# A change to a kernel

A Trainium2 kernel in raw Bass. Each change is traced through the code before it is run; then its result is given, and at the end why.

## The inputs

From the reference program:

~~~python
D_MODEL = 1024
BATCH = 1
SEQ = 256
DEPTH = 2
GRID_W = 64
N_FOURIER_GROUPS = 4
FOURIER_GROUP_DIM = D_MODEL // N_FOURIER_GROUPS
N_HEADS = 16
HEAD_DIM = D_MODEL // N_HEADS
WIN_H_MAX = 8
WIN_W = 16
D_FF_DENSE = 2816
N_EXPERTS = 8
TOP_K = 2
D_FF_EXPERT = 3584
MOE_BLOCK = 256
RMS_EPS = 1e-6
N_EVEN = (DEPTH + 1) // 2
N_ODD = DEPTH // 2
kernel_name = "hybrid_fnet_natten_moe_encoder"
_drawn_inputs = setup_inputs
def setup_inputs(seed: int = 0) -> dict:
    key = jax.random.key(seed)
    ks = jax.random.split(key, 20)
    def w(k, shape, fan_in):
        return jax.random.normal(k, shape, jnp.float32) * (fan_in ** -0.5)
    return {
        "x": jax.random.normal(ks[0], (BATCH, SEQ, D_MODEL), jnp.float32),
        "norm_mix": 1.0 + 0.02 * jax.random.normal(ks[1], (DEPTH, D_MODEL), jnp.float32),
        "norm_ffn": 1.0 + 0.02 * jax.random.normal(ks[2], (DEPTH, D_MODEL), jnp.float32),
        "fourier_w_in": w(ks[3], (N_EVEN, D_MODEL, D_MODEL), D_MODEL),
        "fourier_w_out": w(ks[4], (N_EVEN, D_MODEL, D_MODEL), D_MODEL),
        "nat_w_qkv": w(ks[5], (N_ODD, D_MODEL, 3 * D_MODEL), D_MODEL),
        "nat_rpb": 0.1 * jax.random.normal(ks[6], (N_ODD, N_HEADS, 2 * WIN_H_MAX - 1, 2 * WIN_W - 1), jnp.float32),
        "nat_w_o": w(ks[7], (N_ODD, D_MODEL, D_MODEL), D_MODEL),
        "ffn_w_gate": w(ks[8], (N_EVEN, D_MODEL, D_FF_DENSE), D_MODEL),
        "ffn_w_up": w(ks[9], (N_EVEN, D_MODEL, D_FF_DENSE), D_MODEL),
        "ffn_w_down": w(ks[10], (N_EVEN, D_FF_DENSE, D_MODEL), D_FF_DENSE),
        "router_w": w(ks[11], (N_ODD, D_MODEL, N_EXPERTS), D_MODEL),
        "router_b": 0.01 * jax.random.normal(ks[12], (N_ODD, N_EXPERTS), jnp.float32),
        "expert_w_gate": w(ks[13], (N_ODD, N_EXPERTS, D_MODEL, D_FF_EXPERT), D_MODEL),
        "expert_w_up": w(ks[14], (N_ODD, N_EXPERTS, D_MODEL, D_FF_EXPERT), D_MODEL),
        "expert_w_down": w(ks[15], (N_ODD, N_EXPERTS, D_FF_EXPERT, D_MODEL), D_FF_EXPERT),
        "final_norm": 1.0 + 0.02 * jax.random.normal(ks[16], (D_MODEL,), jnp.float32),
    }
def setup_inputs(seed=0):
    import zlib
    import numpy as np
    out = dict(_drawn_inputs(seed))
    spreads = {}
    factors = {'router_b': 4.34, 'final_norm': 2.865}
    for name, (base, spread) in spreads.items():
        noise = np.random.default_rng([zlib.crc32(name.encode()), seed]).standard_normal(out[name].shape)
        drawn = base * np.exp(spread * noise) if base else spread * noise
        out[name] = __import__('jax').numpy.asarray(drawn.astype(out[name].dtype))
    for name, factor in factors.items():
        out[name] = (out[name] * factor).astype(out[name].dtype)
    return out
~~~

## The kernel

This version passes the check below. Parts that the changes do not touch are left out, as marked.

~~~python
import concourse.bass as bass
from concourse import mybir
from contextlib import ExitStack
import numpy as np
P = 128
D = 1024
S = 256
NB = S // P
KD = D // P
GRID = 64
ROWS = S // GRID
WIN_W = 16
WIN_H_MAX = 8
HEADS = 16
HD = D // HEADS
GROUP = 256
FF = 2816
# ... lines 18 to 20 left out
BANK = 512
PIECE = 2048
RAW = 6
# ... lines 24 to 32 stand in the diff
        tiles = PIECE // width
        v = w.rearrange("(k p) n -> p k n", p=P)
        return [(v[:, k:k + tiles, c0:c0 + width], tiles, width) for k in range(0, KD, tiles)]
    def rows(w, r0, n_rows):
# ... lines 37 to 40 left out
    widths = [BANK] * (FF // BANK) + ([FF % BANK] if FF % BANK else [])
# ... lines 42 to 69 left out
EXPERT, AT = expert_pieces()
PER_EXPERT = len(EXPERT)
assert PER_EXPERT % RAW == 0 and PER_EXPERT % SPLIT == 0
def expert_source(ewg, ewu, ewd, e, j):
    kind, c, half = EXPERT[j]
    v = {"gate": ewg, "up": ewu, "down": ewd}[kind][0].rearrange("e (k p) n -> p (e k) n", p=P)
# ... lines 76 to 83 stand in the diff
    N0 = len(dense)
    dense += [expert_source(ewg, ewu, ewd, 0, j) for j in range(SPLIT)]
    N1 = len(dense)
    def sb(name, shape, dt=f32):
        return nc.alloc_sbuf_tensor(name, shape, dt)
    raw = [sb(f"raw{i}", [P, PIECE]) for i in range(RAW)]
    w_hi = [sb(f"w_hi{i}", [P, PIECE], f32r) for i in range(SPLIT)]
    w_lo = [sb(f"w_lo{i}", [P, PIECE], f32r) for i in range(SPLIT)]
# ... lines 92 to 99 stand in the diff
    ident = sb("ident", [P, P])
    sumsq = sb("sumsq", [P, 5, NB])
    rstd = sb("rstd", [P, 5, NB])
# ... lines 103 to 105 left out
    hidT_hi = [sb(f"hidT_hi{i}", [P, BANK], f32r) for i in range(2)]
    hidT_lo = [sb(f"hidT_lo{i}", [P, BANK], f32r) for i in range(2)]
    def width_of(shape):
        return -(-4 * int(np.prod(shape[1:])) // 32) * 32
    def layout(entries, off):
        made = {}
        for name, shape, dt in entries:
# ... lines 113 to 119 stand in the diff
    attn_l = bias_l + [("qk", [P, 2, NB, BANK], f32), ("qT", [P, KD, S], f32), ("kT", [P, KD, S], f32),
                       ("v", [P, NB, D], f32), ("probT", [P, 2, NB * S], f32), ("neg_max", [P, 2, NB], f32),
                       ("p_sum", [P, NB, HEADS], f32), ("p_inv", [P, NB, HEADS], f32)]
# ... lines 123 to 130 left out
             ("g2", [P, NB], f32), ("weight", [P, NB, NE], f32), ("slot", [P, NB, 2 * NE], f32),
             ("most", [P, 1], f32), ("flag", [P, 1], i32)]
    arena_start = -(-nc.sbuf_base // 32) * 32
# ... lines 134 to 140 stand in the diff
    TY = [T[0], T[1], Y[0], Y[1]]
    GU = [G[0], G[1], U[0], U[1]]
# ... lines 143 to 145 left out
        return bk[:].rearrange("p (k s) -> p k s", k=4)
    def sem(name):
# ... lines 148 to 155 stand in the diff
    dft_hi_done, dft_lo_done, u_psum, u_hi_done, u_lo_done = (sem(n) for n in ("dft_hi_done", "dft_lo_done", "u_psum", "u_hi_done", "u_lo_done"))
    pt_psum, pt_hi_done, pt_lo_done, ft_psum, ft_hi_done, ft_lo_done, fo_psum = (sem(n) for n in (
        "pt_psum", "pt_hi_done", "pt_lo_done", "ft_psum", "ft_hi_done", "ft_lo_done", "fo_psum"))
    d_gate, d_silu, d_up, d_hid, d_hidT, d_hidT_hi, d_hidT_lo, d_down, d_added = (sem("d_" + n) for n in (
# ... lines 160 to 167 stand in the diff
        sem("e_" + n) for n in ("silu", "hid", "hidT", "hidT_hi", "hidT_lo", "selT", "selT_copy",
                                "sel", "gather", "xhi", "xlo", "yhi", "ylo", "scatter", "added"))
    moe_done, fin_done = sem("moe_done"), sem("fin_done")
    NLAST = at["wo"][-1][-1]
    DC = len(widths)
    EXPERTS = {0: (0, NE), 1: (NE, 2 * NE)}
    def piece(j, E, back=0):
        return j + 1 - back if E is None else E * PER_EXPERT + (N0 + j + 1 - back)
    def slot_of(j, E, n):
# ... lines 177 to 183 stand in the diff
    def projected(eng, first_block, c, pieces, b):
        if b < NB - 1:
            eng.wait_ge(first_block, c + 1)
        else:
            eng.wait_ge(piece_used, pieces[-1] + 1)
# ... lines 189 to 191 left out
    def _(sp):
        def load(j, E, src, tiles):
            s = slot_of(j, E, RAW)
# ... lines 195 to 204 stand in the diff
                e = E % NE if j < PER_EXPERT else (E + 1) % NE
                src, tiles, _ = expert_source(ewg, ewu, ewd, e, j % PER_EXPERT)
                load(j, E, src, tiles)
        with sp.Fori(*EXPERTS[0]) as E:
            expert_loads(E)
        sp.wait_ge(flag_done, 1)
# ... lines 211 to 219 left out
    def _(pool):
        def rstds(i):
# ... lines 222 to 224 left out
            nc.gpsimd.tensor_tensor(rstd[:, i], rstd[:, i], half_power[:], ALU.pow).then_inc(rstd_done, 1)
# ... lines 226 to 228 left out
        pool.wait_ge(a_pv, HEADS)
        for n, g in enumerate((norm_ffn[1:2, :], final_norm.rearrange("(a n) -> a n", a=1))):
            pool.dma_start(mo["gain"][:, n], g.partition_broadcast(P).rearrange("p a n -> p (a n)")).then_inc(s_gain, 16)
        pool.dma_start(mo["rw"][:], router_w[0].rearrange("(k p) n -> p k n", p=P)).then_inc(s_rout, 16)
        pool.dma_start(mo["rb"][:], router_b[0:1, :].partition_broadcast(P).rearrange("p a n -> p (a n)")).then_inc(s_rout, 16)
        pool.dma_start(mo["before"][:], before_c).then_inc(s_rout, 16)
# ... lines 235 to 245 stand in the diff
        made = [0]
        def split_hi(j, E):
# ... lines 248 to 250 left out
            if has_before(j, E, SPLIT):
                act.wait_ge(piece_used, piece(j, E, SPLIT))
            nc.scalar.activation(w_hi[w][:], raw[s][:], ACT.Copy).then_inc(hi_made, 1)
        def split_past(n):
# ... lines 255 to 283 stand in the diff
            for b in range(NB):
                projected(act, u_psum, c, at["w_in"][c], b)
                nc.scalar.activation(fo["u_hi"][:, b, BANK * c:BANK * (c + 1)], (G, U)[c][b][:], ACT.Copy,
                                     scale=rstd[:, 0, b:b + 1]).then_inc(u_hi_done, 1)
            if c == 0:
                act.wait_ge(s_dft, 16)
                nc.scalar.activation(fo["dft_hi"][:], fo["dft_raw"][:], ACT.Copy).then_inc(dft_hi_done, 1)
        for g in range(KD // 2 + 1):
            for m in (2 * g, 2 * g + 1) if g < KD // 2 else ():
                act.wait_ge(pt_psum, m + 1)
                if m >= PT:
                    act.wait_ge(ft_psum, m // 2 * 2 - PT + 2)
                nc.scalar.activation(fo["pt_hi"][:, m % PT], T[m % 2][:], ACT.Copy).then_inc(pt_hi_done, 1)
# ... lines 297 to 306 stand in the diff
                if c:
                    projected(act, d_down, c - 1, at["down"][c - 1], b)
                nc.scalar.activation(hidT_hi[b][:, :widths[c]], HT(c)[b][:, :widths[c]], ACT.Copy).then_inc(d_hidT_hi, 1)
        act.wait_ge(rstd_done, 2)
        for c in range(DC):
            w = widths[c]
            split_past(at["gate"][c][-1])
            for b in range(NB):
                projected(act, d_gate, c, at["gate"][c], b)
                if c:
                    act.wait_ge(d_hid, NB * (c - 1) + b + 1)
                nc.scalar.activation(silu_g[b][:, :w], G[b][:, :w], ACT.Silu, scale=rstd[:, 1, b:b + 1]).then_inc(d_silu, 1)
# ... lines 319 to 330 stand in the diff
            if 2 <= c < 4:
                act.wait_ge(qkT_psum, 2 * (c - 1))
            dst = att["qk"][:, c % 2, 0] if c < 4 else att["v"][:, 0, BANK * (c - 4):BANK * (c - 3)]
            nc.scalar.activation(dst, (G, U)[c % 2][0][:], ACT.Copy, scale=rstd[:, 2, 0:1]).then_inc(qkv_act, 1)
            if 1 <= c < 5:
# ... lines 336 to 338 left out
                nc.scalar.activation(dst[:, m:m + 2], two((T, Y)[(c - 1) % 2][0]), ACT.Copy).then_inc(qT_act, 1)
        for i in range(HEADS + 2):
            if i < HEADS:
# ... lines 342 to 344 left out
                for b in range(NB):
                    last = nc.scalar.activation(hid[i % 2][:, S * b:S * (b + 1)], silu_g[i % 2][:, S * b:S * (b + 1)],
                                                ACT.Exp, bias=att["neg_max"][:, i % 2, b:b + 1],
                                                accum_out=att["p_sum"][:, NB - 1 - b, i:i + 1])
                    last.then_inc(a_exp, 1)
            if 2 <= i < HEADS + 2:
                g = i - 2
                act.wait_ge(a_pT, g + 1)
                if g >= 2:
                    act.wait_ge(a_pv, g - 1)
                nc.scalar.activation(att["probT"][:, g % 2], T[g % 2][:], ACT.Copy).then_inc(a_pTcopy, 1)
# ... lines 356 to 372 stand in the diff
            act.wait_ge(e_gather, E1)
            for q in range(2):
                last = nc.scalar.activation(mo["xg_hi"][:, 4 * q:4 * q + 4], four((G, U)[q][1]), ACT.Copy)
            last.then_inc(e_xhi, 1)
        def silu(E, c):
            act.wait_ge(piece_used, piece(AT["gate", c, 1], E))
            if c != 1:
                act.wait_ge(e_hid, E * STEPS + max(c - 1, 0))
            nc.scalar.activation(silu_g[c % 2][:], G[c % 2][:], ACT.Silu).then_inc(e_silu, 1)
# ... lines 382 to 415 left out
    def _(dve):
# ... lines 417 to 426 left out
        def split_past(n):
            while made[0] < min(n + SPLIT, N1):
                split_lo(made[0], None)
                made[0] += 1
        def rest(out_, whole, hi):
            return nc.vector.tensor_tensor(out_, whole, hi.bitcast(f32), ALU.subtract)
# ... lines 433 to 440 stand in the diff
                    last = rest_scaled(act_lo[:, kk], two(STREAM[i][q])[:, k], gains[:, i, kk:kk + 1], act_hi[:, kk])
                last.then_inc(act_lo_done, 1)
        def add_projection(pieces, psum, i):
            for c in range(2):
                split_past(pieces[c][-1])
                for b in range(NB):
                    projected(dve, psum, c, pieces[c], b)
# ... lines 448 to 464 stand in the diff
            split_past(at["w_in"][c][-1])
            for b in range(NB):
                dve.wait_ge(u_hi_done, NB * c + b + 1)
                cs = slice(BANK * c, BANK * (c + 1))
                rest_scaled(fo["u_lo"][:, b, cs], (G, U)[c][b][:], rstd[:, 0, b:b + 1], fo["u_hi"][:, b, cs]).then_inc(u_lo_done, 1)
            if c == 0:
                dve.wait_ge(dft_hi_done, 1)
                rest(fo["dft_lo"][:], fo["dft_raw"][:], fo["dft_hi"][:]).then_inc(dft_lo_done, 1)
        for g in range(KD // 2 + 1):
            for m in (2 * g, 2 * g + 1) if g < KD // 2 else ():
                dve.wait_ge(pt_hi_done, m + 1)
                rest(fo["pt_lo"][:, m % PT], T[m % 2][:], fo["pt_hi"][:, m % PT]).then_inc(pt_lo_done, 1)
# ... lines 477 to 484 stand in the diff
                rest(hidT_lo[b][:, :widths[c]], HT(c)[b][:, :widths[c]], hidT_hi[b][:, :widths[c]]).then_inc(d_hidT_lo, 1)
        def add_down(c):
            for b in range(NB):
# ... lines 488 to 491 left out
                last.then_inc(d_added, 1)
        dve.wait_ge(rstd_done, 2)
        for c in range(DC):
# ... lines 495 to 499 left out
            for b in range(NB):
                dve.wait_ge(d_silu, NB * c + b + 1)
# ... lines 502 to 504 left out
                nc.vector.scalar_tensor_tensor(out=hid[b][:, :w], in0=U[b][:, :w], scalar=rstd[:, 1, b:b + 1],
                                               in1=silu_g[b][:, :w], op0=ALU.mult, op1=ALU.mult).then_inc(d_hid, 1)
# ... lines 507 to 522 stand in the diff
            projected(dve, qkv_psum, c, at["qkv"][c], 1)
            if 2 <= c < 4:
                dve.wait_ge(qkT_psum, 2 * (c - 1))
            dst = att["qk"][:, c % 2, 1] if c < 4 else att["v"][:, 1, BANK * (c - 4):BANK * (c - 3)]
            nc.vector.tensor_scalar(dst, (G, U)[c % 2][1][:], rstd[:, 2, 1:2], None, ALU.mult).then_inc(qkv_dve, 1)
            if 1 <= c < 5:
                dve.wait_ge(qkT_psum, 2 * c)
                dst = att["qT"] if c < 3 else att["kT"]
# ... lines 531 to 539 stand in the diff
            nc.vector.reciprocal(att["p_inv"][:, :, hs], att["p_sum"][:, :, hs]).then_inc(a_inv, 1)
            dve.wait_ge(a_inv, hg + 1)
            dve.wait_ge(a_pv, HEADS // 2 * (hg + 1))
# ... lines 543 to 546 left out
            last.then_inc(a_out, 1)
        for i in range(HEADS):
            if i == HEADS // 2 + 4:
                outputs(0)
            if i < HEADS:
                dve.wait_ge(a_score, i + 1)
                if i >= 2:
                    dve.wait_ge(a_exp, NB * (i - 1))
                nc.vector.scalar_tensor_tensor(out=silu_g[i % 2][:].rearrange("p (n k) -> p n k", n=NB), in0=two(G[i % 2]), scalar=float(HD) ** -0.5,
                                               in1=head_bias(i), op0=ALU.mult,
                                               op1=ALU.add).then_inc(a_biased, 1)
                dve.wait_ge(a_biased, i + 1)
                nc.vector.tensor_reduce(att["neg_max"][:, i % 2], silu_g[i % 2][:].rearrange("p (b k) -> p b k", b=NB),
                                        AX.X, ALU.max, negate=True).then_inc(a_max, 1)
        outputs(1)
# ... lines 562 to 571 stand in the diff
        def each_token(t):
            return t.unsqueeze(2).to_broadcast(full)
# ... lines 574 to 577 left out
        for n, (src, one) in enumerate((("logit", "first"), ("rest", "second"))):
# ... lines 579 to 586 left out
                link(nc.vector.scalar_tensor_tensor(out=mo["rest"][:], in0=mo["first"][:], scalar=-3e38,
                                                    in1=mo["logit"][:], op0=ALU.mult, op1=ALU.add))
# ... lines 589 to 624 left out
        def result_rest(E):
            dve.wait_ge(e_yhi, E + 1)
            for q in range(2):
                cs = slice(BANK * q, BANK * (q + 1))
                last = rest(mo["y_lo"][:, cs], Y[q][:], mo["y_hi"][:, cs])
            last.then_inc(e_ylo, 1)
        def add_result(E, e):
            dve.wait_ge(e_scatter, E + 1)
            for b in range(NB):
                for q in range(2):
                    part = h[:, b, BANK * q:BANK * (q + 1)]
                    src = T[q] if b == 0 else (G, U)[q][1]
# ... lines 637 to 654 left out
                    add_result(E, e)
                split_lo(j + SPLIT, E)
# ... lines 657 to 663 stand in the diff
        link(nc.vector.tensor_tensor(mo["g2"][:], mo["ratio"][:], mo["g1"][:], ALU.mult))
        link(nc.vector.tensor_tensor(mo["first"][:], mo["first"][:], each_token(mo["g1"][:]), ALU.mult))
# ... lines 666 to 683 left out
        for b in range(NB):
            nc.vector.scalar_tensor_tensor(out=hn[:, b], in0=h[:, b], scalar=rstd[:, 4, b:b + 1], in1=mo["gain"][:, 1],
                                           op0=ALU.mult, op1=ALU.mult).then_inc(fin_done, 1)
    @block.tensor
    def _(pe):
        def ready(j, E):
            pe.wait_ge(lo_made, piece(j, E))
        def parts(j, E, tiles):
            w = slot_of(j, E, SPLIT)
            return [t[:].rearrange("p (k n) -> p k n", k=tiles) for t in (w_hi[w], w_lo[w])]
        def three(out_, xh, xl, wh, wl, start, stop):
# ... lines 695 to 709 stand in the diff
                                     wh[:, k], wl[:, k], kk == 0, kk == KD - 1)
# ... lines 711 to 744 stand in the diff
                pe.wait_ge(u_lo_done, NB)
            if m == KD // 2:
# ... lines 747 to 753 left out
        def channel_dft(m):
# ... lines 755 to 758 left out
            terms = [(k, part) for k in range(2) for part in range(2)]
# ... lines 760 to 765 left out
        for g in range(KD // 2 + 1):
            for m in (2 * g, 2 * g + 1) if g < KD // 2 else ():
                token_dft(m)
# ... lines 769 to 777 stand in the diff
                if c and c < DC - 1:
                    pe.wait_ge(d_added, NB * c)
# ... lines 780 to 782 left out
        def down(c, between=lambda: None):
            pieces = at["down"][c]
            for j in pieces:
                ready(j, None)
            pe.wait_ge(d_hidT_lo, NB * (c + 1))
            for b in range(NB):
                if b:
                    between()
                if c:
                    pe.wait_ge(d_added, NB * (c - 1) + b + 1)
                for n, j in enumerate(pieces):
                    wh, wl = parts(j, None, KROW)
                    for k in range(KROW):
                        kk = KROW * n + k
                        for q in range(2):
                            cs = slice(BANK * q, BANK * (q + 1))
                            last = three((Y, T)[b][q][:], hidT_hi[b][:, P * kk:P * (kk + 1)], hidT_lo[b][:, P * kk:P * (kk + 1)],
                                         wh[:, k, cs], wl[:, k, cs], kk == 0, kk == KROW * len(pieces) - 1)
                    if b == NB - 1:
# ... lines 802 to 823 stand in the diff
            if c >= 2:
                pe.wait_ge(qT_act, c - 1)
                pe.wait_ge(qT_dve, c - 1)
            for t in range(2):
                for k in range(2):
                    for b in range(NB):
                        o = S * k + P * b
                        m = 2 * t + k
# ... lines 832 to 844 stand in the diff
        pe.wait_ge(qkv_dve, 6)
        pe.wait_ge(qT_act, 4)
        pe.wait_ge(qT_dve, 4)
        for i in range(HEADS + 3):
            if i < HEADS:
                m, p0 = i // 2, HD * (i % 2)
                if i >= 2:
                    pe.wait_ge(a_biased, i - 1)
# ... lines 853 to 867 left out
            if i >= 3:
# ... lines 869 to 875 left out
                last.then_inc(a_pv, 1)
        for q in range(4):
            pe.wait_ge(a_out, q // 2 + 1)
            for k in range(2):
                for b in range(NB):
                    o, kk = S * k + P * b, 2 * q + k
# ... lines 882 to 890 stand in the diff
            for k in range(KD):
                last = three(G[0][:, NE * b:NE * (b + 1)], act_hi[:, k, P * b:P * (b + 1)], act_lo[:, k, P * b:P * (b + 1)],
# ... lines 893 to 896 left out
        pe.wait_ge(s_rout, 64)
        used = mo["used"]
        nc.tensor.matmul(G[1][:, 0:NE], mo["before"][:], used[:, 0], start=True, stop=True)
        nc.tensor.matmul(G[1][:, NE:2 * NE], mo["ones"][:], used[:, 0], start=True, stop=False)
        nc.tensor.matmul(G[1][:, NE:2 * NE], mo["before"][:], used[:, 1], start=False, stop=True)
# ... lines 902 to 909 left out
        def expert(E, sweep):
            def columns(kind, c, bk):
                for half in range(2):
                    j = AT[kind, c, half]
                    ready(j, E)
                    wh, wl = parts(j, E, KH)
# ... lines 916 to 928 left out
            def down(c, half):
                j = AT["down", c, half]
                ready(j, E)
                if half == 0:
                    pe.wait_ge(e_hidT_lo, E * STEPS + (c + 1))
                    if c == 0:
                        pe.wait_ge(e_ylo, E)
                wh, wl = parts(j, E, KROW)
                for k in range(KROW):
                    kk = KROW * half + k
                    for q in range(2):
                        cs = slice(BANK * q, BANK * (q + 1))
                        last = three(Y[q][:], hidT_hi[c % 2][:, P * kk:P * (kk + 1)], hidT_lo[c % 2][:, P * kk:P * (kk + 1)],
                                     wh[:, k, cs], wl[:, k, cs], c == 0 and kk == 0, c == STEPS - 1 and kk == BANK // P - 1)
                last.then_inc(piece_used, 1)
# ... lines 944 to 977 left out
            for b in range(NB):
                for q in range(2):
                    cs = slice(BANK * q, BANK * (q + 1))
# ... lines 981 to 991 left out
        with pe.If(over):
            pe.wait_ge(e_added, NE)
            pe.wait_ge(e_sel, NE + 2)
            gather()
# ... lines 996 to 1002 stand in the diff
def shape_constants():
    turn = 2 * np.pi * (np.outer(np.arange(S), np.arange(S)) % S) / S
    cos, sin = np.cos(turn) / np.sqrt(S), np.sin(turn) / np.sqrt(S)
    dft = np.concatenate([cos, sin, -sin], 1).astype(np.float32)
# ... lines 1007 to 1027 stand in the diff
    for i, (shape, dtype) in enumerate(_OUTS):
        args.append(nc.dram_tensor(f"out_{i}", shape, mybir.dt.from_np(np.dtype(dtype)), kind="ExternalOutput").ap())
    trunk(nc, *args)
    r = run_bass_kernel_spmd(nc, [arrays], core_ids=[0])
    return r.results[0]["out_0"]
~~~

## The check

Each version is built for the chip and then run in the instruction-level simulator with its race detector on. The run must end, and the outputs must be finite and agree with the reference within bounds. A version can fail by a data race, a semaphore race, a deadlock, NaN or inf, wrong values, a read of memory that it has not written, or a refusal by the build. The simulator fills memory that was never written with NaN and refuses most reads of bytes that still belong to an earlier tile. The race detector takes semaphore waits and drains, with what follows from them, as order. Queue order serves between TensorE's matmuls and transposes, except in the row-tile case below; on another engine it does not order a compute instruction's write after an earlier compute instruction's read, whatever the distance. It also counts as data races, when nothing orders them, two engines on one PSUM bank and 32-partition quadrant, reads included; two matmuls from different row tiles of one tiling mode into one bank and quadrant; and two Pool instructions in which different Q7 cores both read or both write the same 16 partitions, the cores being counted from each operand's start partition. A wait on an engine's compute instruction covers its earlier compute instructions. Most reads of SBUF or PSUM bytes last written under another tensor's name are refused, padding included.

## Change 1, to the kernel above

~~~diff
--- before.py
+++ after.py
@@ -24,9 +24,10 @@
 SPLIT = 3
 KH = PIECE // BANK
 KROW = PIECE // D
-RPB_H, RPB_W = 2 * WIN_H_MAX - 1, 2 * WIN_W - 1
+RPB_W = 2 * WIN_W - 1
 SHIFTS = 2 * ROWS - 2
-BIAS_W = 5
+BIAS_STEPS = 4
+SLIDE = 2 * GRID - 1
 MASKED = -1e30
 def dense_pieces(w_in, w_out, ffg, ffu, ffd, qkv, wo):
     def columns(w, c0, width=BANK):
@@ -76,8 +77,8 @@
     if kind == "down":
         return v[:, bass.ds(e * (FFE // P) + (BANK // P * c + KROW * half), KROW), :], KROW, D
     return v[:, bass.ds(e * KD + KH * half, KH), BANK * c:BANK * (c + 1)], KH, BANK
-def trunk(nc, x, norm_mix, norm_ffn, w_in, w_out, w_qkv, rpb, w_o, ffg, ffu, ffd, router_w, router_b,
-          ewg, ewu, ewd, final_norm, gains_c, dft_c, mask_c, band_c, ident_c, before_c, count_c, out):
+def trunk(nc, x, norm_mix, norm_ffn, w_in, w_out, w_qkv, w_o, ffg, ffu, ffd, router_w, router_b,
+          ewg, ewu, ewd, final_norm, gains_c, slide_c, dft_c, mask_c, ident_c, before_c, count_c, out):
     f32, f32r, i32 = mybir.dt.float32, mybir.dt.float32r, mybir.dt.int32
     ALU, ACT, AX = mybir.AluOpType, mybir.ActivationFunctionType, mybir.AxisListType
     dense, at, widths = dense_pieces(w_in[0], w_out[0], ffg[0], ffu[0], ffd[0], w_qkv[0], w_o[0])
@@ -92,8 +93,6 @@
     h = sb("h", [P, NB, D])
     hn = sb("hn", [P, NB, D])
     gains = sb("gains", [P, 4, KD])
-    table = sb("table", [2 * RPB_W, HEADS, SHIFTS])
-    band = sb("band", [2 * RPB_W, P + GRID - 1])
     mask = sb("mask", [P, GRID])
     act_hi = sb("act_hi", [P, KD, S], f32r)
     act_lo = sb("act_lo", [P, KD, S], f32r)
@@ -113,7 +112,7 @@
             made[name] = nc.alloc_sbuf_tensor_at(name, shape, dt, offset=off)
             off += width_of(shape)
         return made
-    bias_l = [("bias", [P, HEADS, SHIFTS, GRID], f32)]
+    bias_l = [("bias", [P, HEADS * SHIFTS, GRID], f32)]
     fourier_l = bias_l + [("dft_hi", [P, NB, 3 * S], f32r), ("dft_lo", [P, NB, 3 * S], f32r),
                           ("u_hi", [P, NB, D], f32r), ("u_lo", [P, NB, D], f32r),
                           ("pt_lo", [P, PT, 2 * S], f32r), ("pt_hi", [P, PT, 2 * S], f32r)]
@@ -134,7 +133,9 @@
     sizes = [sum(width_of(shape) for _, shape, _ in l) for l in (fourier_l, attn_l, moe_l)]
     sb("arena", [P, max(sizes) // 4])
     fo, mo = (layout(l, arena_start) for l in (fourier_l, moe_l))
-    att = layout(attn_l[1:], arena_start + width_of(bias_l[0][1])) | {"bias": fo["bias"]}
+    behind_bias = arena_start + width_of(bias_l[0][1])
+    att = layout(attn_l[1:], behind_bias) | {"bias": fo["bias"]}
+    bias_raw = layout([("bias_raw", [P, HEADS * SHIFTS, GRID], f32)], behind_bias)["bias_raw"]
     fo |= layout([("dft_raw", [P, NB, 3 * S], f32)], arena_start + sum(width_of(shape) for _, shape, _ in fourier_l[:-1]))
     bank = {n: nc.alloc_psum_tensor(f"bank_{n}", [P, BANK], f32) for n in ("G0", "G1", "U0", "U1", "Y0", "Y1", "T0", "T1")}
     G, U, Y, T = ([bank[f"{n}0"], bank[f"{n}1"]] for n in "GUYT")
@@ -148,8 +149,9 @@
         return nc.alloc_semaphore(name)
     raw_in = [sem(f"raw_in{i}") for i in range(RAW)]
     hi_made, lo_made, piece_used = sem("hi_made"), sem("lo_made"), sem("piece_used")
-    s_x, s_const, s_dft, s_mask, s_rout, s_out = (sem(f"s_{n}") for n in ("x", "const", "dft", "mask", "rout", "out"))
-    s_gain = sem("s_gain")
+    s_const, s_dft, s_mask, s_rout, s_gain, s_out = (sem(f"s_{n}") for n in ("const", "dft", "mask", "rout", "gain", "out"))
+    s_bias = [sem(f"s_bias{step}") for step in range(BIAS_STEPS)]
+    s_x = [sem(f"s_x{c}") for c in range(2)]
     h_half, sq_done, rstd_chain, rstd_done, hn_scaled, hn_done = (sem(n) for n in (
         "h_half", "sq_done", "rstd_chain", "rstd_done", "hn_scaled", "hn_done"))
     tr_done, act_hi_done, act_lo_done = sem("tr_done"), sem("act_hi_done"), sem("act_lo_done")
@@ -160,8 +162,8 @@
         "gate", "silu", "up", "hid", "hidT", "hidT_hi", "hidT_lo", "down", "added"))
     qkv_psum, qkv_act, qkv_dve, qkT_psum, qT_act, qT_dve = (sem(n) for n in (
         "qkv_psum", "qkv_act", "qkv_dve", "qkT_psum", "qT_act", "qT_dve"))
-    bias_psum, bias_done, a_score, a_biased, a_max, a_exp, a_inv, a_pT, a_pTcopy, a_pv, a_out, a_oT, a_ohi, a_olo, ao_psum = (sem(n) for n in (
-        "bias_psum", "bias_done", "a_score", "a_biased", "a_max", "a_exp", "a_inv", "a_pT", "a_pTcopy", "a_pv", "a_out", "a_oT", "a_ohi", "a_olo", "ao_psum"))
+    bias_done, a_score, a_biased, a_max, a_exp, a_inv, a_pT, a_pTcopy, a_pv, a_out, a_oT, a_ohi, a_olo, ao_psum = (sem(n) for n in (
+        "bias_done", "a_score", "a_biased", "a_max", "a_exp", "a_inv", "a_pT", "a_pTcopy", "a_pv", "a_out", "a_oT", "a_ohi", "a_olo", "ao_psum"))
     hnr_hi, hnr_lo, rw_hi_done, rw_lo_done, ones_done, logit_psum, gap_done, ratio_done, used_done, rank_psum, flag_done, dve_chain = (sem(n) for n in (
         "hnr_hi", "hnr_lo", "rw_hi_done", "rw_lo_done", "ones_done", "logit_psum", "gap_done", "ratio_done", "used_done", "rank_psum", "flag_done", "dve_chain"))
     e_silu, e_hid, e_hidT, e_hidT_hi, e_hidT_lo, e_selT, e_selT_copy, e_sel, e_gather, e_xhi, e_xlo, e_yhi, e_ylo, e_scatter, e_added = (
@@ -177,7 +179,7 @@
         return (j if E is None else N0 + j) % n
     def has_before(j, E, back):
         return E is not None or j >= back
-    STREAM = [TY, TY, GU, TY]
+    STREAM = [TY, TY, [U[0], U[1], T[0], Y[0]], TY]
     OB = [U, Y]
     def HT(c):
         return G if c == DC - 1 else T
@@ -195,10 +197,12 @@
             if has_before(j, E, RAW):
                 sp.wait_ge(lo_made, piece(j, E, RAW))
             sp.dma_start(raw[s][:].rearrange("p (k n) -> p k n", k=tiles), src).then_inc(raw_in[s], 16)
-        sp.dma_start(h[:], x[0].rearrange("(b p) d -> p b d", p=P)).then_inc(s_x, 16)
+        for c in range(2):
+            cs = slice(BANK * c, BANK * (c + 1))
+            sp.dma_start(h[:, :, cs], x[0, :, cs].rearrange("(b p) d -> p b d", p=P)).then_inc(s_x[c], 16)
         for j, (src, tiles, _) in enumerate(dense):
             load(j, None, src, tiles)
-            if j == 1:
+            if j == 3:
                 sp.dma_start(fo["dft_raw"][:], dft_c.rearrange("(b p) n -> p b n", p=P)).then_inc(s_dft, 16)
         def expert_loads(E):
             for j in range(SPLIT, PER_EXPERT + SPLIT):
@@ -235,11 +239,13 @@
         pool.dma_start(mo["count"][:], count_c).then_inc(s_rout, 16)
         nc.gpsimd.memset(mo["ones"][:], 1.0).then_inc(ones_done, 1)
         nc.gpsimd.memset(mo["slot"][:], -1.0).then_inc(ones_done, 1)
+        pool.wait_ge(s_gain, 32)
+        for c in range(2):
+            pool.wait_ge(h_half, 4 + c + 1)
+            cs = slice(BANK * c, BANK * (c + 1))
+            nc.gpsimd.tensor_tensor(hn[:, :, cs], h[:, :, cs], mo["gain"][:, 0:1, cs].to_broadcast([P, NB, BANK]),
+                                    ALU.mult).then_inc(hn_done, 1)
         rstds(3)
-        pool.wait_ge(s_gain, 32)
-        for b in range(NB):
-            pool.wait_ge(hn_scaled, b + 1)
-            nc.gpsimd.tensor_tensor(hn[:, b], hn[:, b], mo["gain"][:, 0], ALU.mult).then_inc(hn_done, 1)
         rstds(4)
     @block.scalar
     def _(act):
@@ -255,29 +261,29 @@
             while made[0] < min(n + SPLIT, N1):
                 split_hi(made[0], None)
                 made[0] += 1
-        whole = [(s_x, 16), (h_half, 2), (h_half, 4), (h_half, 6), (moe_done, 1)]
+        whole = [(s_x[1], 16), (h_half, 2), (h_half, 4), (h_half, 6), (moe_done, 1)]
         def squares(i):
             act.wait_ge(*whole[i])
-            for b in range(NB):
-                nc.scalar.activation(hn[:, b], h[:, b], ACT.Square, accum_out=sumsq[:, i, b:b + 1]).then_inc(sq_done, 1)
-        def norm_to_act(i):
-            for q in range(4):
+            if i == 0:
+                act.wait_ge(s_x[0], 16)
+            for b in range(NB):
+                terms = mo["hn_hi"] if i == 3 else hn
+                nc.scalar.activation(terms[:, b], h[:, b], ACT.Square, accum_out=sumsq[:, i, b:b + 1]).then_inc(sq_done, 1)
+        def stream_hi(i, half):
+            for q in (2 * half, 2 * half + 1):
                 act.wait_ge(tr_done, 4 * i + q + 1)
                 for k in range(2):
                     last = nc.scalar.activation(act_hi[:, 2 * q + k], two(STREAM[i][q])[:, k], ACT.Copy,
                                                 scale=gains[:, i, 2 * q + k:2 * q + k + 1])
                 last.then_inc(act_hi_done, 1)
-            squares(i)
-        act.dma_start(band[:], band_c).then_inc(s_mask, 16)
-        for half in range(2):
-            d0 = WIN_H_MAX - 1 - (ROWS - 2) - half
-            act.dma_start(table[RPB_W * half:RPB_W * (half + 1)], rpb[:, :, d0:d0 + SHIFTS]).then_inc(s_mask, 16)
-        act.dma_start(mask[:], mask_c).then_inc(s_mask, 16)
         act.dma_start(ident[:], ident_c).then_inc(s_const, 16)
         act.dma_start(gains[:], gains_c).then_inc(s_const, 16)
+        act.dma_start(mask[:], mask_c).then_inc(s_mask, 16)
         act.wait_ge(s_const, 32)
-        norm_to_act(0)
+        stream_hi(0, 0)
+        stream_hi(0, 1)
         split_past(0)
+        squares(0)
         act.wait_ge(rstd_done, 1)
         for c in range(2):
             split_past(at["w_in"][c][-1])
@@ -297,10 +303,18 @@
             for m in (2 * g - 2, 2 * g - 1) if g else ():
                 act.wait_ge(ft_psum, m + 1)
                 nc.scalar.activation(act_hi[:, m], Y[m % 2][:, :S], ACT.Copy).then_inc(ft_hi_done, 1)
-        for c in range(2):
-            split_past(at["w_out"][c][-1])
-        split_past(at["w_out"][-1][-1] + 1)
-        norm_to_act(1)
+        split_past(at["w_out"][0][-1] + 1)
+        stream_hi(1, 0)
+        split_past(at["w_out"][1][-1])
+        stream_hi(1, 1)
+        split_past(at["w_out"][1][-1] + 1)
+        squares(1)
+        def load_bias(step):
+            half, rows = step // 2, HEADS * SHIFTS // 2
+            r0 = rows * (step % 2)
+            src = slide_c[half, r0:r0 + rows, 0:GRID]
+            src = bass.AP(src.tensor, src.offset, [[1, GRID], [SLIDE, rows], [1, GRID]])
+            act.dma_start(bias_raw[GRID * half:GRID * (half + 1), r0:r0 + rows], src).then_inc(s_bias[step], 16)
         def dense_hidden_hi(c):
             for b in range(NB):
                 act.wait_ge(d_hidT, NB * c + b + 1)
@@ -319,12 +333,18 @@
             if c:
                 dense_hidden_hi(c - 1)
             split_past(at["up"][c][-1])
+            if c < BIAS_STEPS:
+                load_bias(c)
             if c:
                 split_past(at["down"][c - 1][-1])
         dense_hidden_hi(DC - 1)
+        split_past(at["down"][-1][-1])
+        stream_hi(2, 0)
+        stream_hi(2, 1)
         split_past(at["down"][-1][-1] + 1)
-        norm_to_act(2)
+        squares(2)
         act.wait_ge(rstd_done, 3)
+        act.wait_ge(bias_done, BIAS_STEPS)
         for c in range(6):
             split_past(at["qkv"][c][-1])
             projected(act, qkv_psum, c, at["qkv"][c], 0)
@@ -356,17 +376,18 @@
         for q in range(4):
             act.wait_ge(a_oT, q + 1)
             nc.scalar.activation(act_hi[:, 2 * q:2 * q + 2], two((G + T)[q]), ACT.Copy).then_inc(a_ohi, 1)
-        for c in range(2):
-            split_past(at["wo"][c][-1] + 1)
+        split_past(at["wo"][0][-1] + 1)
         act.wait_ge(s_rout, 64)
         nc.scalar.activation(mo["rw_hi"][:], mo["rw"][:], ACT.Copy).then_inc(rw_hi_done, 1)
-        norm_to_act(3)
+        stream_hi(3, 0)
+        split_past(at["wo"][1][-1])
+        stream_hi(3, 1)
+        squares(3)
         act.wait_ge(rstd_done, 4)
+        act.wait_ge(hn_done, 2)
         for b in range(NB):
-            nc.scalar.activation(hn[:, b], h[:, b], ACT.Copy, scale=rstd[:, 3, b:b + 1]).then_inc(hn_scaled, 1)
-        for b in range(NB):
-            act.wait_ge(hn_done, b + 1)
-            nc.scalar.activation(mo["hn_hi"][:, b], hn[:, b], ACT.Copy).then_inc(hnr_hi, 1)
+            nc.scalar.activation(mo["hn_hi"][:, b], hn[:, b], ACT.Copy, scale=rstd[:, 3, b:b + 1]).then_inc(hnr_hi, 1)
+        split_past(at["wo"][1][-1] + 1)
         act.wait_ge(gap_done, 1)
         nc.scalar.activation(mo["ratio"][:], mo["gap"][:], ACT.Exp).then_inc(ratio_done, 1)
         def gather_hi(E1):
@@ -433,8 +454,8 @@
         def rest_scaled(out_, whole, scale, hi):
             return nc.vector.scalar_tensor_tensor(out=out_, in0=whole, scalar=scale, in1=hi.bitcast(f32),
                                                   op0=ALU.mult, op1=ALU.subtract)
-        def norm_to_act(i):
-            for q in range(4):
+        def stream_lo(i, half):
+            for q in (2 * half, 2 * half + 1):
                 dve.wait_ge(act_hi_done, 4 * i + q + 1)
                 for k in range(2):
                     kk = 2 * q + k
@@ -448,17 +469,24 @@
                     part = h[:, b, BANK * c:BANK * (c + 1)]
                     last = nc.vector.tensor_tensor(part, (G, U)[c][b][:], part, ALU.add)
                 last.then_inc(h_half, 1)
+                if c == 0:
+                    split_past(pieces[0][-1] + 1)
+                stream_lo(i, c)
             split_past(pieces[-1][-1] + 1)
-        dve.wait_ge(s_mask, 64)
-        for n, w0 in enumerate(range(0, GRID, BIAS_W)):
-            nw = min(BIAS_W, GRID - w0)
-            dve.wait_ge(bias_psum, n + 1)
-            full = [P, HEADS * SHIFTS, nw]
-            nc.vector.tensor_tensor(att["bias"][:, :, :, w0:w0 + nw].rearrange("p h s w -> p (h s) w"),
-                                    GU[n % 4][:, :HEADS * SHIFTS * nw].rearrange("p (w x) -> p x w", w=nw),
-                                    mask[:, w0:w0 + nw].unsqueeze(1).to_broadcast(full), ALU.add).then_inc(bias_done, 1)
+        def mask_bias(step):
+            half, rows = step // 2, HEADS * SHIFTS // 2
+            p0, r0 = GRID * half, rows * (step % 2)
+            dve.wait_ge(s_bias[step], 16)
+            if step == 0:
+                dve.wait_ge(s_mask, 16)
+            full = [GRID, rows, GRID]
+            a = bias_raw[p0:p0 + GRID, r0:r0 + rows]
+            back = bass.AP(a.tensor, a.offset + GRID - 1, [a.ap[0], [GRID, rows], [-1, GRID]])
+            nc.vector.tensor_tensor(fo["bias"][p0:p0 + GRID, r0:r0 + rows], back,
+                                    mask[p0:p0 + GRID].unsqueeze(1).to_broadcast(full), ALU.add).then_inc(bias_done, 1)
         dve.wait_ge(s_const, 32)
-        norm_to_act(0)
+        stream_lo(0, 0)
+        stream_lo(0, 1)
         split_past(0)
         dve.wait_ge(rstd_done, 1)
         for c in range(2):
@@ -477,8 +505,7 @@
             for m in (2 * g - 2, 2 * g - 1) if g else ():
                 dve.wait_ge(ft_hi_done, m + 1)
                 rest(act_lo[:, m], Y[m % 2][:, :S], act_hi[:, m]).then_inc(ft_lo_done, 1)
-        add_projection(at["w_out"], fo_psum, 0)
-        norm_to_act(1)
+        add_projection(at["w_out"], fo_psum, 1)
         def hidden_lo(c):
             for b in range(NB):
                 dve.wait_ge(d_hidT_hi, NB * c + b + 1)
@@ -507,16 +534,18 @@
             if c:
                 split_past(at["down"][c - 1][-1])
                 add_down(c - 1)
+                if c <= BIAS_STEPS:
+                    mask_bias(c - 1)
         hidden_lo(DC - 1)
         split_past(at["down"][-1][-1])
         for q in range(2):
-            for b in range(NB):
-                projected(dve, d_down, DC - 1, at["down"][-1], b)
+            projected(dve, d_down, DC - 1, at["down"][-1], q)
+            for b in range(NB):
                 part = h[:, b, BANK * q:BANK * (q + 1)]
                 last = nc.vector.tensor_tensor(part, (Y, T)[b][q][:], part, ALU.add)
             last.then_inc(h_half, 1)
+            stream_lo(2, q)
         split_past(at["down"][-1][-1] + 1)
-        norm_to_act(2)
         dve.wait_ge(rstd_done, 3)
         for c in range(6):
             split_past(at["qkv"][c][-1])
@@ -531,9 +560,9 @@
                 m = 4 * ((c - 1) % 2)
                 nc.vector.tensor_copy(dst[:, m + 2:m + 4], two((T, Y)[(c - 1) % 2][1])).then_inc(qT_dve, 1)
         def head_bias(i):
-            a = att["bias"][:, i]
+            a = att["bias"][:, SHIFTS * i:SHIFTS * (i + 1)]
             return bass.AP(a.tensor, a.offset, [a.ap[0], [(ROWS - 2) * GRID, NB], [1, S]])
-        dve.wait_ge(bias_done, -(-GRID // BIAS_W))
+        dve.wait_ge(bias_done, BIAS_STEPS)
         def outputs(hg):
             hs = slice(HEADS // 2 * hg, HEADS // 2 * (hg + 1))
             dve.wait_ge(a_exp, NB * HEADS // 2 * (hg + 1))
@@ -562,10 +591,9 @@
         for q in range(4):
             dve.wait_ge(a_ohi, q + 1)
             rest(act_lo[:, 2 * q:2 * q + 2], two((G + T)[q]), act_hi[:, 2 * q:2 * q + 2]).then_inc(a_olo, 1)
-        add_projection(at["wo"], ao_psum, 2)
         dve.wait_ge(rw_hi_done, 1)
         rest(mo["rw_lo"][:], mo["rw"][:], mo["rw_hi"][:]).then_inc(rw_lo_done, 1)
-        norm_to_act(3)
+        add_projection(at["wo"], ao_psum, 3)
         dve.wait_ge(rstd_done, 4)
         dve.wait_ge(logit_psum, 1)
         full = [P, NB, NE]
@@ -657,7 +685,7 @@
         select(0, 0)
         for b in range(NB):
             dve.wait_ge(hnr_hi, b + 1)
-            rest(mo["hn_lo"][:, b], hn[:, b], mo["hn_hi"][:, b]).then_inc(hnr_lo, 1)
+            rest_scaled(mo["hn_lo"][:, b], hn[:, b], rstd[:, 3, b:b + 1], mo["hn_hi"][:, b]).then_inc(hnr_lo, 1)
         dve.wait_ge(ratio_done, 1)
         link(nc.vector.tensor_scalar(mo["den"][:], mo["ratio"][:], 1.0, None, ALU.add))
         link(nc.vector.reciprocal(mo["g1"][:], mo["den"][:]))
@@ -695,15 +723,13 @@
             nc.tensor.matmul(out_, xh, wh, start=start, stop=False)
             nc.tensor.matmul(out_, xh, wl, start=False, stop=False)
             return nc.tensor.matmul(out_, xl, wh, start=False, stop=stop)
-        def project(pieces, banks, width, done, wait_banks=lambda: None, wait_act=lambda n: None):
+        def project(pieces, banks, width, done, before=lambda n, b: None):
             for n, j in enumerate(pieces):
                 tiles = PIECE // width
                 ready(j, None)
-                wait_act(n)
-                if n == 0:
-                    wait_banks()
                 wh, wl = parts(j, None, tiles)
                 for b in range(NB):
+                    before(n, b)
                     for k in range(tiles):
                         kk = tiles * n + k
                         last = three(banks[b][:, :width], act_hi[:, kk, P * b:P * (b + 1)], act_lo[:, kk, P * b:P * (b + 1)],
@@ -711,34 +737,37 @@
                     if n == len(pieces) - 1 and b < NB - 1:
                         last.then_inc(done, 1)
                 last.then_inc(piece_used, 1)
-        def transpose_stream(i):
-            for q in range(4):
-                if i == 0:
-                    pe.wait_ge(s_x, 16)
-                else:
-                    pe.wait_ge(h_half, 2 * (i - 1) + q // 2 + 1)
+        def transpose_stream(i, half):
+            if i == 0:
+                pe.wait_ge(s_x[half], 16)
+            else:
+                pe.wait_ge(h_half, 2 * (i - 1) + half + 1)
+            for q in (2 * half, 2 * half + 1):
                 for k in range(2):
                     for b in range(NB):
                         o = S * k + P * b
                         kk = 2 * q + k
                         last = nc.tensor.transpose(STREAM[i][q][:, o:o + P], h[:, b, P * kk:P * (kk + 1)], ident[:])
                 last.then_inc(tr_done, 1)
-        def stream_in_act(i):
-            return lambda n, halves=2: pe.wait_ge(act_lo_done, 4 * i + min(2 * (n + 1), 4))
-        pe.wait_ge(s_mask, 64)
-        for n, w0 in enumerate(range(0, GRID, BIAS_W)):
-            if n >= 4:
-                pe.wait_ge(bias_done, n - 3)
-            for w in range(w0, min(w0 + BIAS_W, GRID)):
-                o = HEADS * SHIFTS * (w - w0)
-                last = nc.tensor.matmul(GU[n % 4][:, o:o + HEADS * SHIFTS], band[:, GRID - 1 - w:P + GRID - 1 - w],
-                                        table[:], start=True, stop=True)
-            last.then_inc(bias_psum, 1)
+        def stream_first(i):
+            def before(n, b):
+                if (n, b) == (1, 0):
+                    transpose_stream(i, 0)
+            return before
+        def stream_second(i):
+            def before(n, b):
+                if (n, b) == (0, 0):
+                    pe.wait_ge(act_lo_done, 4 * i + 2)
+                if (n, b) == (0, 1) and i > 0:
+                    transpose_stream(i, 1)
+                if (n, b) == (1, 0):
+                    pe.wait_ge(act_lo_done, 4 * i + 4)
+            return before
         pe.wait_ge(s_const, 32)
-        transpose_stream(0)
-        pe.wait_ge(bias_done, -(-GRID // BIAS_W))
-        for c in range(2):
-            project(at["w_in"][c], (G, U)[c], BANK, u_psum, wait_act=stream_in_act(0))
+        transpose_stream(0, 0)
+        transpose_stream(0, 1)
+        project(at["w_in"][0], G, BANK, u_psum, stream_second(0))
+        project(at["w_in"][1], U, BANK, u_psum)
         pe.wait_ge(dft_lo_done, 1)
         def token_dft(m):
             if m == 0:
@@ -769,9 +798,8 @@
             for m in (2 * g - 2, 2 * g - 1) if g else ():
                 channel_dft(m)
         pe.wait_ge(ft_lo_done, KD)
-        for c in range(2):
-            project(at["w_out"][c], (G, U)[c], BANK, fo_psum)
-        transpose_stream(1)
+        project(at["w_out"][0], G, BANK, fo_psum)
+        project(at["w_out"][1], U, BANK, fo_psum, stream_first(1))
         def hidden_transposes(c):
             for b in range(NB):
                 pe.wait_ge(d_hid, NB * c + b + 1)
@@ -802,22 +830,33 @@
                         last.then_inc(piece_used, 1)
                 if b < NB - 1:
                     last.then_inc(d_down, 1)
+        def last_down():
+            (j,) = at["down"][DC - 1]
+            ready(j, None)
+            pe.wait_ge(d_hidT_lo, NB * DC)
+            pe.wait_ge(d_added, NB * (DC - 1))
+            wh, wl = parts(j, None, KROW)
+            for q in range(2):
+                for b in range(NB):
+                    if (q, b) == (1, 1):
+                        transpose_stream(2, 0)
+                    for k in range(KROW):
+                        last = three((Y, T)[b][q][:], hidT_hi[b][:, P * k:P * (k + 1)], hidT_lo[b][:, P * k:P * (k + 1)],
+                                     wh[:, k, BANK * q:BANK * (q + 1)], wl[:, k, BANK * q:BANK * (q + 1)], k == 0, k == KROW - 1)
+                last.then_inc((d_down, piece_used)[q], 1)
         for c in range(DC):
-            def gate_banks():
-                if c:
-                    pe.wait_ge(d_silu, NB * c)
-            def up_banks():
-                if c:
-                    pe.wait_ge(d_hid, NB * c)
-            project(at["gate"][c], G, widths[c], d_gate, gate_banks, stream_in_act(1) if c == 0 else lambda n: None)
-            if c:
+            if c == 0:
+                project(at["gate"][0], G, widths[0], d_gate, stream_second(1))
+            else:
+                pe.wait_ge(d_silu, NB * c)
+                project(at["gate"][c], G, widths[c], d_gate)
                 hidden_transposes(c - 1)
-            project(at["up"][c], U, widths[c], d_up, up_banks)
+                pe.wait_ge(d_hid, NB * c)
+            project(at["up"][c], U, widths[c], d_up)
             if 0 < c < DC - 1:
                 down(c - 1)
         down(DC - 2, lambda: hidden_transposes(DC - 1))
-        down(DC - 1)
-        transpose_stream(2)
+        last_down()
         def transpose_qk(c):
             pe.wait_ge(qkv_act, c + 1)
             pe.wait_ge(qkv_dve, c + 1)
@@ -832,13 +871,10 @@
                         last = nc.tensor.transpose((T, Y)[c % 2][t][:, o:o + P], att["qk"][:, c % 2, b, P * m:P * (m + 1)], ident[:])
                 last.then_inc(qkT_psum, 1)
         for c in range(6):
-            def qkv_banks():
-                if c < 2:
-                    pe.wait_ge(act_lo_done, 4 * 2 + 4)
-                else:
-                    pe.wait_ge(qkv_act, c - 1)
-                    pe.wait_ge(qkv_dve, c - 1)
-            project(at["qkv"][c], (G, U)[c % 2], BANK, qkv_psum, qkv_banks)
+            if c >= 2:
+                pe.wait_ge(qkv_act, c - 1)
+                pe.wait_ge(qkv_dve, c - 1)
+            project(at["qkv"][c], (G, U)[c % 2], BANK, qkv_psum, stream_second(2) if c == 0 else lambda n, b: None)
             if 1 <= c < 5:
                 transpose_qk(c - 1)
         pe.wait_ge(qkv_act, 6)
@@ -882,9 +918,9 @@
                     last = nc.tensor.transpose((G + T)[q][:, o:o + P], hn[:, b, P * kk:P * (kk + 1)], ident[:])
             last.then_inc(a_oT, 1)
         pe.wait_ge(a_olo, 4)
-        for c in range(2):
-            project(at["wo"][c], (G, U)[c], BANK, ao_psum)
-        transpose_stream(3)
+        project(at["wo"][0], G, BANK, ao_psum)
+        project(at["wo"][1], U, BANK, ao_psum, stream_first(3))
+        transpose_stream(3, 1)
         pe.wait_ge(rw_lo_done, 1)
         pe.wait_ge(act_lo_done, 4 * 3 + 4)
         for b in range(NB):
@@ -996,7 +1032,7 @@
             with pe.Fori(*EXPERTS[1]) as E:
                 expert(E, 1)
     block.__exit__(None, None, None)
-_INS = ["x", "norm_mix", "norm_ffn", "fourier_w_in", "fourier_w_out", "nat_w_qkv", "nat_rpb", "nat_w_o",
+_INS = ["x", "norm_mix", "norm_ffn", "fourier_w_in", "fourier_w_out", "nat_w_qkv", "nat_w_o",
         "ffn_w_gate", "ffn_w_up", "ffn_w_down", "router_w", "router_b", "expert_w_gate", "expert_w_up",
         "expert_w_down", "final_norm"]
 _OUTS = [((1, S, D), "float32")]
@@ -1007,21 +1043,21 @@
     q, k = np.arange(P)[:, None] % GRID, np.arange(GRID)[None, :]
     start = np.clip(q - WIN_W // 2, 0, GRID - WIN_W)
     mask = np.where((k >= start) & (k < start + WIN_W), 0.0, MASKED).astype(np.float32)
-    band = np.zeros((2, RPB_W, P + GRID - 1), np.float32)
-    j = np.arange(RPB_W)
-    for half in range(2):
-        band[half, j, GRID * (half + 1) - 1 + WIN_W - 1 - j] = 1.0
     before = np.triu(np.ones((P, P), np.float32), 1)
     count = np.tile(np.arange(S, dtype=np.float32), (P, 1))
-    return {"dft": dft, "mask": mask, "band": band.reshape(2 * RPB_W, -1), "ident": np.eye(P, dtype=np.float32), "before": before, "count": count}
+    return {"dft": dft, "mask": mask, "ident": np.eye(P, dtype=np.float32), "before": before, "count": count}
 def kernel(**inputs):
     import concourse.bacc as bacc
     from concourse.bass_utils import run_bass_kernel_spmd
     nc = bacc.Bacc("TRN2", target_bir_lowering=False, num_devices=1, dynamic_dma_scratch_size=8192)
     arrays, args = {}, []
-    inputs["nat_rpb"] = np.transpose(inputs["nat_rpb"][0], (2, 0, 1))
+    slide = np.zeros((2, HEADS, SHIFTS, SLIDE), np.float32)
+    for half in range(2):
+        d0 = WIN_H_MAX - 1 - (ROWS - 2) - half
+        slide[half, :, :, GRID - WIN_W:GRID - WIN_W + RPB_W] = inputs["nat_rpb"][0][:, d0:d0 + SHIFTS, ::-1]
+    slide = slide.reshape(2, HEADS * SHIFTS, SLIDE)
     gains = np.stack([inputs["norm_mix"], inputs["norm_ffn"]], 1).reshape(4, KD, P).transpose(2, 0, 1)
-    for name, a in [(n, inputs[n]) for n in _INS] + [("gains", gains)] + list(shape_constants().items()):
+    for name, a in [(n, inputs[n]) for n in _INS] + [("gains", gains), ("slide", slide)] + list(shape_constants().items()):
         a = np.ascontiguousarray(a)
         arrays[f"in_{name}"] = a
         args.append(nc.dram_tensor(f"in_{name}", a.shape, mybir.dt.from_np(a.dtype), kind="ExternalInput").ap())
~~~

### Trace

1. Hunks in order.
- Constants: `BIAS_STEPS = 4`, `SLIDE = 127`. `trunk` loses rpb and band and gains `slide_c`.
- SBUF: `table` and `band` go; `bias` becomes [P, 96, 64]; `bias_raw` is laid at `behind_bias`.
- Semaphores: `s_x` becomes two and `s_bias` four; `bias_psum` goes.
- STREAM[2] becomes U0, U1, T0, Y0.
- SP: x loads in two halves; dft loads after j == 3.
- Pool: hn = h * gain, per column half, before `rstds(3)`.
- ACT: `stream_hi` by halves, `squares` later (i = 3 into `hn_hi`), `load_bias`, `hn_hi` scaled by rstd.
- DVE: `stream_lo` inside `add_projection`, `mask_bias`, last down by q, `rw_lo` earlier, `hn_lo` by `rest_scaled`.
- PE: transposes inside `project`, `last_down`, bias matmuls removed.
- Host: builds `slide`.

2. Arguments. `_INS` gives 16 names through final_norm, then gains, slide, dft, mask, ident, before, count, then out. The signature has that order.

3. Are the bias values the old ones? `[[1, GRID], [SLIDE, rows], [1, GRID]]` puts slide[r][p + x] in bias_raw[p, r, x]; the largest index is 63 + 63 = 126 of 127, in range. `back` starts at +63 and steps -1, so column w holds slide[p + 63 - w]. The table is stored from 48 in reversed order, giving rpb index 30 - (p + 15 - w) = w - p + 15. The old band has its one at j = w - q + 15: equal. d0 is 5 - half with 6 shifts, as before. Entries outside the table are finite zeros under the mask.

4. Operand legality of `mask_bias`. For step 2, p0 = 64 and r0 = 0; both SBUF inputs and the output start at partition 64, so the two-quadrant hazard the Trainium skill describes for VectorE is absent. Only the last dim is reversed and it stays in its row. The load has 64 partitions of 48 runs of 256 bytes, far below the HWDGE descriptor limit. Its source repeats, its destination does not.

5. Does `bias_raw` hit live bytes? It takes 96*64*4 = 24576 bytes behind bias. In the Fourier layout these are dft_hi (6144), dft_lo (6144), u_hi (8192) and 4096 of u_lo. PE reads those in token_dft, and dft_hi and dft_lo also in channel_dft. `load_bias(0)` is issued after ACT waited on gate[0], which follows all of token_dft and channel_dft on PE, and PE had waited for the writers. In the attention layout the same bytes are qk, qT and kT (3 * 8192). ACT has `act.wait_ge(bias_done, BIAS_STEPS)` before qkv. DVE writes qk after a PE count; PE waited on `act_lo_done`, incremented by DVE after every `mask_bias`, so even DVE's own write after read has a wait chain. Every byte read by step s is loaded under `s_bias[s]`. Steps 0 to 3 load at c = 0..3 and mask at c = 1..4, with DC = 6: all four run.

6. Does `stream_hi(1, 0)` overwrite act_hi still in use by w_out? In `project(at["w_out"][1], ..., stream_first(1))` the transposes come at (1, 0), after n = 0 used kk 0..3 for both b. `tr_done` 5 and 6 release writes to kk 0..3 only; n = 1 reads kk 4..7. The second half is transposed at gate[0] (0, 1), after w_out ended. Gate reads kk 0..3 after `act_lo_done` 6 and kk 4..7 after 8. The regions are disjoint at every point.

7. Can that interleaving deadlock? Let w_out be pieces p-1, p, p+1, p+2 and gate[0] be p+3, p+4. DVE at c = 0 makes lo through p+2 (needs piece_used p), adds, raises h_half to 1, then makes p+3 (needs p+1), before `stream_lo(1, 0)`. ACT makes p+3 before `stream_hi(1, 0)`. PE's ready for p+2 and p+3 are therefore met. At c = 1 DVE and ACT make p+4 with piece_used p+2, which n = 0 of w_out[1] gives. h_half 2 needs w_out finished; PE's wait for it stands at gate (0, 1), so nothing circles. ready(p+4) is met by then.

8. `last_down`. The last width is 256, so one piece with KROW = 2 row tiles, matching k = 0..1. q = 0 fills Y0 and T0; while DVE adds them PE writes Y1, and it writes U0, U1 and T1 after `h_half` 3. Different banks, no collision. U was read by DVE under d_hid, which `hidden_transposes(DC - 1)` awaited.

9. Stream 2's second half goes to T0 and Y0 after h_half 4, when DVE has read both. `transpose_qk` enters T after qkv[1], behind `act_lo_done` 12. qkv[1] enters U behind the same. G held the last hidden transposes, closed by d_hidT_lo NB*DC. For pieces, with down's last j, DVE and ACT make j+1 and j+2 by `split_past(at["down"][-1][-1])` before streaming, so both qkv[0] pieces are ready.

10. Does `rw_hi_done` placed before `add_projection` circle? With wo pieces a..a+3, ACT's `split_past(at["wo"][0][-1] + 1)` makes a+4, needing piece_used a+2. PE gets that from a and a+1, whose lo DVE made at qkv c = 5. So PE finishes wo[0] without DVE, ACT makes rw_hi, and DVE goes on. For PE's n = 1 of wo[1], DVE makes a+2 and a+3 in its c = 0 split, before `stream_lo(3, 0)`. DVE's later a+6 waits for ACT, which waits only for rstd_done 4 and hn_done 2 from Pool; Pool needs h_half 6 and sq_done, both already given.

11. hn in the router part. Pool writes half c after h_half 5 or 6. PE's last transposes of hn precede ao_psum, which DVE awaited before those counts. `squares(3)` no longer writes hn, so ACT and Pool do not meet there. Its scratch `hn_hi` lies over attention data, all consumed by h_half 6; the later Copy into hn_hi follows `rstd_done` 4, which depends on sq_done. Then hn_hi = round(hn * rstd), and DVE forms hn * rstd - hn_hi after hnr_hi: the sum is h * gain * rstd, the old value. The lines of `moe_l` are partly left out; distinct names in one layout get distinct bytes.

12. Other order on h. Its halves land under separate semaphores; PE waits each, and `squares(0)` waits both. DVE's in-place adds follow rstd_done 1, 2 and 3, which cover ACT's square reads. After stream 3, `add_result` comes behind hnr_hi and the expert chain, covering Pool's reads. s_mask now has one DMA and a wait of 16; s_const has two and 32. Each new count has a single incrementing source.

13. Space: table and band are freed and bias_raw lies inside the arena, so usage falls.

14. Weighing: no fault emerged. The riskiest access is the early rewriting of act_hi and act_lo during the second w_out and wo column block. It closes on `if (n, b) == (1, 0):`, which puts the transposes after the last read of kk 0..3. Next is bias_raw over qk, closed by `act.wait_ge(bias_done, BIAS_STEPS)`. The remaining doubt is in unseen lines and the hand-built access patterns. The forecast is that the version passes.

Verdict before the run: it passes the check (chance of passing: 85 in 100).

### Result

The version passed the check.

## Why change 1 passed

A near version failed with a semaphore race:

~~~text
SemaphoreRace: DVE (I-2229) waits for semaphore $153 s_bias >= 16, which can be met by Activation (I-1076) (incremented it to 16) and also by Activation (I-1099) (incremented it to 32): on hardware the wait may pass after either.
~~~

From that version to this one:

~~~diff
--- before.py
+++ after.py
@@ -151,4 +151,5 @@
     hi_made, lo_made, piece_used = sem("hi_made"), sem("lo_made"), sem("piece_used")
     s_const, s_dft, s_mask, s_rout, s_gain, s_out = (sem(f"s_{n}") for n in ("const", "dft", "mask", "rout", "gain", "out"))
+    s_bias = [sem(f"s_bias{step}") for step in range(BIAS_STEPS)]
     s_x = [sem(f"s_x{c}") for c in range(2)]
     h_half, sq_done, rstd_chain, rstd_done, hn_scaled, hn_done = (sem(n) for n in (
@@ -162,6 +163,6 @@
     qkv_psum, qkv_act, qkv_dve, qkT_psum, qT_act, qT_dve = (sem(n) for n in (
         "qkv_psum", "qkv_act", "qkv_dve", "qkT_psum", "qT_act", "qT_dve"))
-    s_bias, bias_done, a_score, a_biased, a_max, a_exp, a_inv, a_pT, a_pTcopy, a_pv, a_out, a_oT, a_ohi, a_olo, ao_psum = (sem(n) for n in (
-        "s_bias", "bias_done", "a_score", "a_biased", "a_max", "a_exp", "a_inv", "a_pT", "a_pTcopy", "a_pv", "a_out", "a_oT", "a_ohi", "a_olo", "ao_psum"))
+    bias_done, a_score, a_biased, a_max, a_exp, a_inv, a_pT, a_pTcopy, a_pv, a_out, a_oT, a_ohi, a_olo, ao_psum = (sem(n) for n in (
+        "bias_done", "a_score", "a_biased", "a_max", "a_exp", "a_inv", "a_pT", "a_pTcopy", "a_pv", "a_out", "a_oT", "a_ohi", "a_olo", "ao_psum"))
     hnr_hi, hnr_lo, rw_hi_done, rw_lo_done, ones_done, logit_psum, gap_done, ratio_done, used_done, rank_psum, flag_done, dve_chain = (sem(n) for n in (
         "hnr_hi", "hnr_lo", "rw_hi_done", "rw_lo_done", "ones_done", "logit_psum", "gap_done", "ratio_done", "used_done", "rank_psum", "flag_done", "dve_chain"))
@@ -314,5 +315,5 @@
             src = slide_c[half, r0:r0 + rows, 0:GRID]
             src = bass.AP(src.tensor, src.offset, [[1, GRID], [SLIDE, rows], [1, GRID]])
-            act.dma_start(bias_raw[GRID * half:GRID * (half + 1), r0:r0 + rows], src).then_inc(s_bias, 16)
+            act.dma_start(bias_raw[GRID * half:GRID * (half + 1), r0:r0 + rows], src).then_inc(s_bias[step], 16)
         def dense_hidden_hi(c):
             for b in range(NB):
@@ -476,5 +477,5 @@
             half, rows = step // 2, HEADS * SHIFTS // 2
             p0, r0 = GRID * half, rows * (step % 2)
-            dve.wait_ge(s_bias, 16 * (step + 1))
+            dve.wait_ge(s_bias[step], 16)
             if step == 0:
                 dve.wait_ge(s_mask, 16)
~~~

The place most easily broken is the bias load: four DMAs on the Activation queue, each followed on DVE by its own wait. `load_bias(c)` is issued at c = 0..3 and `mask_bias(c - 1)` runs at c = 1..4. Nothing makes ACT hold back the load of step 1 until DVE has passed its wait for step 0, so two loads can be in flight.

The line that keeps it right is `s_bias = [sem(f"s_bias{step}") for step in range(BIAS_STEPS)]`, used by `.then_inc(s_bias[step], 16)` and `dve.wait_ge(s_bias[step], 16)`. Each semaphore has one incrementing DMA, so 16 means that this load has landed.

The near version used one `s_bias` and waited for `16 * (step + 1)`. Its message names DVE's wait for 16, which Activation I-1076 or I-1099 could meet. The rule comes from the message and from the Trainium skill's DMA page: increments of two DMAs in flight on one semaphore mix, because the engines finish independently, so a threshold may pass before the earlier DMA has landed. The skill asks for one semaphore per in-flight slot.

The overlay of `bias_raw` on later attention buffers is closed by `act.wait_ge(bias_done, BIAS_STEPS)` and, for DVE, by PE's waits on `act_lo_done`.

On a chip. No chip run of this version is shown, and a pass in the simulator leaves that open.

The trace in hindsight. The forecast was right. Step 5 reached the deciding line with "Every byte read by step s is loaded under `s_bias[s]`", and step 12 adds that each new count has a single incrementing source; neither says why sharing would fail.

The recounts hold: 24576 bytes, index 126, d_down 6, h_half 5 and 6.

Steps 7 and 10 rest partly on piece splitting whose lines are left out, and step 11 on the part of `moe_l` not printed. The pass settles these doubts for the simulator only.

To carry over. When one DMA is cut into several that can be in flight together, check that each has its own semaphore, that a wait separates them, or that the reader waits only for the total; without such a wait, rising thresholds below the total on a shared one do not tell which has landed.
